# A change to a kernel

A Trainium2 kernel in raw Bass. Each change is traced through the code before it is run; then its result is given, and at the end why.

## The inputs

From the reference program:

~~~python
D_MODEL = 1024
BATCH = 1
SEQ = 128
DEPTH = 4
DEC_BATCH = 1
DEC_SEQ = 256
PAST_LEN = 128
GRID_W = 64
N_MIXERS = 3
N_GMLP_LAYERS = (DEPTH + 2) // 3
N_SSD_LAYERS = (DEPTH + 1) // 3
N_HGRN_LAYERS = DEPTH // 3
ALPHA = (2.0 * DEPTH) ** 0.25
BETA = (8.0 * DEPTH) ** -0.25
LN_EPS = 1e-5
GMLP_CHUNK = 128
GMLP_WIDTH = 2 * D_MODEL
GMLP_GROUPS = 8
GMLP_GROUP_DIM = GMLP_WIDTH // GMLP_GROUPS
SSD_INNER = 2 * D_MODEL
SSD_HEADDIM = 64
SSD_HEADS = SSD_INNER // SSD_HEADDIM
SSD_GROUPS = 4
SSD_STATE = 128
SSD_CONV = 3
SSD_CHUNK = 128
SSD_CONV_DIM = SSD_INNER + 2 * SSD_GROUPS * SSD_STATE
SSD_IN_DIM = SSD_INNER + SSD_CONV_DIM + 2 * SSD_HEADS
HGRN_HEADS = 8
HGRN_KDIM = 128
HGRN_VDIM = D_MODEL // HGRN_HEADS
HGRN_KW = HGRN_HEADS * HGRN_KDIM
HGRN_VW = HGRN_HEADS * HGRN_VDIM
HGRN_CHUNK = 64
HGRN_IN_DIM = 3 * HGRN_KW + 2 * HGRN_VW
N_EXPERTS = 16
N_EXPERT_GROUPS = 4
EXPERTS_PER_GROUP = N_EXPERTS // N_EXPERT_GROUPS
TOP_K = 2
D_EXPERT = 256
~~~

The reference program's inputs, by name, type and shape:

~~~text
x_prompt: float32 [1, 128, 1024]
x_sample: float32 [1, 256, 1024]
state_ssd: float32 [1, 1, 2, 32, 64, 128]
state_hgrn: float32 [1, 1, 2, 8, 128, 128]
c: float32 [1, 1024]
c_ctx: float32 [1024]
w_mod: float32 [4, 1024, 6144]
b_mod: float32 [4, 6144]
ln_g: float32 [4, 2, 1024]
ln_b: float32 [4, 2, 1024]
gmlp_w_in: float32 [2, 1024, 4096]
gmlp_ln_g: float32 [2, 2048]
gmlp_ln_b: float32 [2, 2048]
gmlp_w_s: float32 [2, 8, 128, 128]
gmlp_b_s: float32 [2, 8, 128]
gmlp_w_out: float32 [2, 2048, 1024]
ssd_w_in: float32 [1, 1024, 5184]
ssd_conv_w: float32 [1, 3, 3072]
ssd_conv_b: float32 [1, 3072]
ssd_dt_bias: float32 [1, 2, 32]
ssd_a_log: float32 [1, 2, 32]
ssd_d_skip: float32 [1, 32]
ssd_norm_g: float32 [1, 2048]
ssd_w_out: float32 [1, 2048, 1024]
hgrn_w_in: float32 [1, 1024, 5120]
hgrn_lb_logits: float32 [4, 2, 1024]
hgrn_norm_g: float32 [1, 128]
hgrn_w_out: float32 [1, 1024, 1024]
moe_w_router: float32 [1024, 16]
moe_b_router: float32 [16]
moe_w_gu: float32 [4, 16, 1024, 512]
moe_w_down: float32 [4, 16, 256, 1024]
~~~

## The kernel

This version passes the check below. Parts that the changes do not touch are left out, as marked.

~~~python
import math
from contextlib import ExitStack
import concourse.bass as bass
import numpy as np
from concourse import mybir
F32 = mybir.dt.float32
F32R = mybir.dt.float32r
U32 = mybir.dt.uint32
I32 = mybir.dt.int32
BF16 = mybir.dt.bfloat16
ALU = mybir.AluOpType
ACT = mybir.ActivationFunctionType
AX = mybir.AxisListType
P = 128
# ... lines 15 to 17 left out
T = LC + LS
NT = T // P
# ... lines 20 to 29 left out
HH = 8
LEVELS = 7
# ... lines 32 to 96 left out
    slots, fills, before, held, count, narrow, i = [], [], [], {}, [0] * RING, 0, 0
# ... lines 98 to 121 left out
def trunk(nc, A, O):
# ... lines 123 to 135 left out
    with ctx:
# ... lines 137 to 161 left out
        ident = fixed("ident", [P, P])
# ... lines 163 to 256 left out
        hq = ar("hq", [P, HH, T], F32, 0)
        span = HH * T
        hk_flat = ar("hk", [P, 2 * span + P], F32, 12)
        hf_flat = ar("hf", [P, 2 * span + P], F32, 36)
        hk, hf = [a[:, 0:2 * span].rearrange("p (d h t) -> p d h t", d=2, h=HH) for a in (hk_flat, hf_flat)]
        hoh = ar("hoh", [P, HH, T], F32R, 12)
        hol = ar("hol", [P, HH, T], F32R, 24)
        hv = ar("hv", [P, NT, D], F32, 60)
        lvl = ar("lvl", [P, LEVELS, P], U32, 72)
        uws = [ar("uw0", [P, 2, T], F32, 76), ar("uw1", [P, 2, T], F32, 79), ar("uw2", [P, 2, T], F32, 85.75)]
        att = yr("att", [P, T], F32, 10)
        hs0 = yr("hs0", [P, 2, HH, P], F32, 0)
# ... lines 269 to 277 left out
        hrt = ar("hrt", [P, NT, HH], F32, 83)
        hrr = ar("hrr", [P, NT, HH], F32, 83.25)
        ps = ctx.enter_context(nc.psum_tensor("ps", [P, 8, 512], F32))
        def bank(b):
            return ps[:, b, 0:T]
        raw_in = [sem(f"raw_in{i}") for i in range(RING)]
        hst_out = [sem(f"hst_out{d}") for d in range(2)]
        names = """cols_in x_in consts_set hi_ready lo_ready sub_done w_sub wq_ready mac_step pe_mod_used mod_row mod_summed mod_read cond_ready
# ... lines 286 to 294 left out
            hgrn_in q_evac f_act k_ready f_ln scan_ready vi_evac u_sub u_exp uw_ready lv_done lv_read
            kh_exp kh_ready khT_done khT_read hst_done hs1_ready qe_exp qe_ready o_done o_read
            hms_done hstd rr_ready bc_done g_evac hg_act gated hon_ready hoh_ready hol_ready hmask_set conv_pad st_out edec_ready lb_act lb_vec""".split()
        S = {n: sem(n) for n in names}
# ... lines 299 to 302 left out
        def _(sp):
            def load(c, src):
# ... lines 305 to 316 left out
                fill(c, src)
            def fill(c, src):
                dst = ring[:, slot_of[c], :].rearrange("p (k n) -> p k n", k=src.shape[1])
                sp.dma_start(dst, src).then_inc(raw_in[slot_of[c]], 16)
# ... lines 321 to 335 left out
            for j in range(START_MODS):
                load_mod(0, j // 2 + MOD_GROUP * (j % 2))
                if j == 3:
                    sp.dma_start(x[:, :, :], A["x_t"]).then_inc(S["x_in"], 16)
                    sp.dma_start(h32[:, :, 0:LS], A["pos_t"]).then_inc(S["x_in"], 16)
                    sp.dma_start(ident[:, :], A["masks"][:, 0:P]).then_inc(S["x_in"], 16)
                    sp.dma_start(le0[:, :], A["masks"][:, P:2 * P]).then_inc(S["const_in"], 16)
                    sp.dma_start(wrt[:, :, :], A["w_router"].rearrange("(k p) e -> p k e", p=P)).then_inc(S["router_in"], 16)
            for l in range(DEPTH):
# ... lines 345 to 380 left out
                else:
# ... lines 382 to 384 left out
                    sp.dma_start(lvl[:, :, :], A["levels"]).then_inc(S["hgrn_in"], 16)
# ... lines 386 to 397 left out
                for what, j in moe_order(l):
# ... lines 399 to 401 left out
                    w, e = divmod(j, EG)
# ... lines 403 to 406 left out
                    one = slice(w * EG + e, w * EG + e + 1) if w < NG else bass.ds(first[w] + e, 1)
# ... lines 408 to 412 left out
            for d in range(2):
                sp.wait_ge(hst_out[d], 16 * HH)
# ... lines 415 to 425 left out
        def toks(t):
            return slice(t * P, (t + 1) * P)
        def act_ssd(act, l, feed):
            for j in range(24):
# ... lines 430 to 443 left out
                if j == 3:
                    act.wait_ge(S["acs_done"], 3)
                    act.activation(acst[:, :, :].rearrange("p t n -> p (t n)"), bank(6), ACT.Copy).then_inc(S["dt_act"], 1)
# ... lines 447 to 457 left out
            for n in range(15):
                act.wait_ge(S["xpose_done"], n + 1)
                t, g = divmod(n, 5)
                dst = xt[:, t, g * 512:(g + 1) * 512] if g < 4 else bt[:, t, :]
                act.activation(dst, ps[:, 4 + n % 4, :], ACT.Copy).then_inc(S["xpose_read"], 1)
            for g in range(SG_):
                act.wait_ge(S["cb_done"], g + 1)
                act.activation(cb[:, :, :].rearrange("p t n -> p (t n)"), bank(6 + g % 2), ACT.Copy).then_inc(S["cb_read"], 1)
# ... lines 466 to 494 left out
            for j in range(17):
                if j % 2 == 0 and j < 8:
                    feed(sb((l, "z"), SCAN_Z + j // 2) + 3)
                if j % 2 == 0 and 2 <= j < 10:
# ... lines 499 to 502 left out
                    act.activation(szt[:, f % 2, :], bank(f % 4), ACT.Silu).then_inc(S["z_act"], 1)
# ... lines 504 to 512 left out
            act.activation(srr[:, :], bank(6), ACT.Sqrt, bias=eps[:, 0:1], scale=0.5).then_inc(S["rms_std"], 1)
            for m in range(8):
                feed(sb((l, "out"), 2 * m + 2) + 3)
        def pool_ssd(pool, l, feed):
            pool.memset(stg[:, :, :], 0.0).then_inc(S["conv_pad"], 1)
            feed(sb((l, "z")) + 3)
            for u in range(24):
                if (u % 6) // 2:
# ... lines 521 to 524 left out
                    pool.tensor_tensor(e, e,
                                       bc[:, 4 + g, toks(t)].unsqueeze(1).to_broadcast([P, 8, P]), ALU.mult).then_inc(S["ce_ready"], 1)
                if u % 6 and z_of(u - 1) is not None:
                    feed(sb((l, "z"), z_of(u - 1)) + 3)
            for j in range(16):
                feed(sb((l, "z"), min(SCAN_Z + j // 2, 15)) + 3)
                pool.wait_ge(S["syh_ready"], j + 1)
                pool.tensor_tensor(syl[:, j, :], sgy[:, j % 2, :], syh[:, j, :].bitcast(F32), ALU.subtract).then_inc(S["syl_ready"], 1)
        def pe_ssd(pe, l, claim, release, full, by_token, out_tiles, product, row_blocks, full_block):
# ... lines 534 to 536 left out
            def dt_block(k):
                w = slice(k * P + 64, (k + 1) * P)
                for t in range(NT):
                    o = ps[:, 4, t * 64:(t + 1) * 64]
                    pe.matmul(o, hh[:, k, toks(t)], whi[:, (nth[s] + 1) % SPL, w], start=(k + t == 0), stop=False)
                    pe.matmul(o, hl[:, k, toks(t)], whi[:, (nth[s] + 1) % SPL, w], start=False, stop=False)
                    ins = pe.matmul(o, hh[:, k, toks(t)], wlo[:, (nth[s] + 1) % SPL, w], start=False, stop=(k == KD - 1 and t == NT - 1))
                return ins
            first = [(0, dt_block, 2)]
            for j in range(2):
                pe.wait_ge(S["lo_ready"], nth[sb((l, "xs"), j)] + 1)
                claim(j, "stage_ready", j + 1)
                first.append((j, full_block(sb((l, "xs"), j), bank(j)), 1))
            row_blocks(l, *first)
            for j in range(24):
                s = sb((l, "xs"), j)
                pe.wait_ge(S["lo_ready"], nth[s] + 1)
                if j >= 2:
                    claim(j % 4, "stage_ready", j + 1)
                    full(s, bank(j % 4), hh, hl)
# ... lines 557 to 568 left out
                if j == 2:
                    pe.wait_ge(S["dt_vec"], 4)
                    claim(6, "dt_vec", 5)
                    for t in range(NT):
                        for o in (0, 64):
                            ins = pe.matmul(ps[o:o + 64, 6, toks(t)], acs[:, t, :], ident[:, :], start=True, stop=True)
                    ins.then_inc(S["acs_done"], 1)
            pe.wait_ge(S["dt_act"], 5)
            for n in range(15):
                t, g = divmod(n, 5)
                pe.wait_ge(S["xbc_ready"], 4 * g + 4)
                claim(4 + n % 4, "xpose_read", n + 1)
                for i in range(4):
                    src = xs[:, 4 * g + i, toks(t)] if g < 4 else bc[:, i, toks(t)]
                    ins = pe.transpose(ps[:, 4 + n % 4, i * P:(i + 1) * P], src, ident[:, :])
                ins.then_inc(S["xpose_done"], 1)
            pe.wait_ge(S["xbc_ready"], 24)
            def sums(u, first):
                t, h0 = (u % 6) // 2, (u // 6) * 8 + (u % 2) * 4
                for d in range(2):
                    for r in range(4):
                        h = d * 32 + h0 + r
                        ins = pe.matmul(ps[:, 2 * (u % 2) + d, r * P:(r + 1) * P], pick[:, h:h + 1].to_broadcast([P, P]),
# ... lines 592 to 600 left out
            def differ(u):
# ... lines 602 to 604 left out
                for d in range(2):
                    b = ps[:, 2 * (u % 2) + d, :].rearrange("p (r n) -> p r n", r=4)
                    c = d * 32 + h0
                    pe.matmul(b, acst[:, t, :], drop[:, c:c + 4].unsqueeze(2).to_broadcast([P, 4, P]), start=True, stop=False)
                    pe.matmul(b, ident_r[:, :], lim_r[:, d, :].unsqueeze(1).to_broadcast([P, 4, P]), start=False, stop=False)
                sums(u, False).then_inc(S["diff_done"], 1)
            def z_half(f, part):
# ... lines 612 to 615 left out
                for k in range(4 * part, 4 * part + 4):
                    w = slice(k * P, (k + 1) * P)
                    ins = product(bank(4 + f % 2), whi[:, nth[s] % SPL, w], wlo[:, nth[s] % SPL, w], hh[:, k, :], hl[:, k, :],
# ... lines 619 to 621 left out
            for g in range(SG_):
# ... lines 623 to 625 left out
                for t in range(NT):
                    ins = pe.matmul(ps[:, 6 + g % 2, toks(t)], bc[:, g, toks(t)], bc[:, 4 + g, toks(t)], start=True, stop=True)
# ... lines 628 to 642 left out
                for u in range(6 * g, 6 * g + 6):
# ... lines 644 to 659 left out
                    for r in range(4):
                        o = ps[64 * (r % 2):64 * (r % 2) + 64, 6 + u % 2, (r // 2) * P:(r // 2 + 1) * P]
                        hc = slice((4 * q + r) * SP_, (4 * q + r + 1) * SP_)
# ... lines 663 to 671 left out
            def squares(j):
                pe.wait_ge(S["gsq_ready"], j + 1)
                pe.matmul(bank(6), mean_d[:, :], ssq[:, j % 2, :], start=(j == 0),
                          stop=(j == 15)).then_inc(S["rms_done"], 1)
            claim(6, "rms_std", 1)
            for j in range(16):
                if j % 2 == 0 and j < 8:
# ... lines 679 to 682 left out
                    full(s, bank(f % 4), hh, hl)
# ... lines 684 to 688 left out
        def dve_ssd(dve, l, link, start_residual, residual, out_chunk_mods, mod_take):
            w3 = lambda n: dtw[:, n, :].rearrange("p (t h) -> p t h", t=NT)
            dve.wait_ge(S["sub_done"], nth[sb((l, "dt"))] + 2)
            link(dve.tensor_tensor(w3(0), ps[:, 4, 0:NT * 64].rearrange("p (t h) -> p t h", t=NT),
                                   c_("dtb", 0, 64).unsqueeze(1).to_broadcast([P, NT, 64]), ALU.add))
# ... lines 694 to 699 left out
            link(dve.tensor_tensor(dtw[:, 5, :], dtw[:, 2, :], dtw[:, 5, :], ALU.subtract))
# ... lines 701 to 705 left out
            dve.scalar_tensor_tensor(out=dta[:, :, :], in0=dt[:, :, :], scalar=-1.0,
                                     in1=ea[:, :].unsqueeze(1).to_broadcast([P, NT, 64]), op0=ALU.mult,
# ... lines 708 to 710 left out
            dve.tensor_tensor(dend[:, :, :].rearrange("p t h -> p (t h)"), ps[:, 5, 0:NT * 64],
                              acs[:, :, :].rearrange("p t h -> p (t h)"), ALU.subtract).then_inc(S["dt_vec"], 1)
# ... lines 713 to 716 left out
            link(dve.tensor_copy(ident_r[:, :], ident[:, :]))
            link(dve.tensor_tensor(pick[:, :], ident[:, 0:64], ident[:, 64:P], ALU.add))
            link(dve.tensor_scalar(drop[:, :], pick[:, :].bitcast(F32), -1.0, None, ALU.mult))
            for j in range(24):
                if j == 3:
                    dve.wait_ge(S["dt_act"], 6)
                    dve.tensor_tensor(acst[64:P, :, :].rearrange("p t n -> p (t n)"), bank(6)[64:P, :],
                                      acst[64:P, :, :].rearrange("p t n -> p (t n)").bitcast(F32), ALU.subtract).then_inc(S["dt_vec"], 1)
# ... lines 725 to 732 left out
            heads = lambda a, t, d, g: a[:, t, d * 32 + 8 * g:d * 32 + 8 * g + 8].unsqueeze(2).to_broadcast([P, 8, SP_])
            by_head = lambda a: a.rearrange("p (h w) -> p h w", w=SP_)
            def y_out(u):
                t, g, q = (u % 6) // 2, u // 6, u % 2
                dve.wait_ge(S["ydone"], u + 1)
                for i in range(2):
                    f = 4 * g + 2 * q + i
                    ins = dve.scalar_tensor_tensor(out=xs[:, f, toks(t)], in0=xs[:, f, toks(t)], scalar=c_("dskip", f),
# ... lines 741 to 796 left out
            for m in range(KD):
                out_chunk_mods(l, m, 1)
                dve.wait_ge(S["sub_done"], nth[sb((l, "out"), 2 * m + 1)] + 1)
                link(dve.tensor_tensor(sout[:, m % 2, :], bank(m % 4), srr[:, :], ALU.mult))
# ... lines 801 to 803 left out
        def act_hgrn(act, l, feed):
# ... lines 805 to 807 left out
            for j in range(8):
# ... lines 809 to 811 left out
                act.activation(hq[:, j, :], bank(j % 4), ACT.Copy).then_inc(S["q_evac"], 1)
            for j in range(16):
# ... lines 814 to 816 left out
                act.activation(hk[:, j // 8, j % 8, :], bank(j % 4), ACT.Sigmoid).then_inc(S["f_act"], 1)
# ... lines 818 to 828 left out
            def head_over(h):
                act.wait_ge(S["o_done"], h + 1)
                act.activation(hq[:, h, :], bank(2), ACT.Copy)
                act.activation(hk[:, 1, h, :], bank(2), ACT.Square).then_inc(S["o_read"], 1)
            def key_decay(h, i):
# ... lines 834 to 838 left out
                act.activation(hkh[:, n % 2, :], hf[:, d, h, toks(t)], ACT.Exp, scale=-1.0,
# ... lines 840 to 852 left out
                act.wait_ge(S["stout_read"], 2 * SG_ + 2 * h + j + 1)
                act.dma_start(O["n_hgrn"][:, j, h, :], hsto[j][:, :]).then_inc(hst_out[j], 16)
            for i in range(4):
                key_decay(0, i)
            state_out(0, 0)
            state_out(0, 1)
            for h in range(HH):
                more = h + 1 < HH
                for j in range(LEVELS):
# ... lines 862 to 868 stand in the diff
                            act.wait_ge(S["sub_done"], nth[sb((l, "g"), h - 1)] + 1)
                            act.activation(hf[:, 0, h - 1, :], bank(GATE_BANK), ACT.Copy).then_inc(S["g_evac"], 1)
                        state_decay(h)
                    if j < 4 and more:
                        key_decay(h + 1, j)
                    if j == 2:
                        if h:
                            head_over(h - 1)
                        act.activation(hqe[:, :, :], hf[:, :, h, LC:T], ACT.Exp).then_inc(S["qe_exp"], 1)
# ... lines 878 to 881 left out
            for j in range(HH - 1):
                act.activation(hf[:, 0, j, :], hf[:, 0, j, :], ACT.Silu).then_inc(S["hg_act"], 1)
            head_over(HH - 1)
            act.wait_ge(S["hms_done"], 1)
            act.activation(hrt[:, :, :], ps[:, 2, SUM_COL:SUM_COL + NT * HH].rearrange("p (t h) -> p t h", h=HH), ACT.Sqrt, bias=eps[:, 0:1],
                           scale=1.0 / P).then_inc(S["hstd"], 1)
            act.wait_ge(S["sub_done"], nth[sb((l, "g"), HH - 1)] + 1)
            act.activation(hf[:, 0, HH - 1, :], bank(GATE_BANK), ACT.Silu).then_inc(S["hg_act"], 1)
            for d in range(2):
                act.wait_ge(hst_out[d], 16 * HH)
            for j in range(HH):
# ... lines 893 to 899 left out
        def halves(a, j):
            return a.rearrange("p (b two n) -> p b two n", two=2, n=1 << j)
        def two_rows(a, start, stride):
            return a[:, start:start + 2 * stride].rearrange("p (two y) -> p two y", two=2)
        def blocks(a, x, j):
            return a[:, :, x:x + T].rearrange("p two (b x) -> p b two x", x=2 << j)[:, :, :, 0:1 << j]
        def paired(a, h, j):
            return blocks(two_rows(a, 0, span + (1 << j)), h * T, j)
        def crossed(h, j):
            hw = 1 << j
            start = max(0, (h + 1) * T + 2 * hw - span)
            return blocks(two_rows(hf_flat, start, span - hw)[:, ::-1, :], h * T + hw - start, j)
        def border(h, j, rev=False):
            a = two_rows(hf_flat, 0, span + 1)
            a = a[:, ::-1, :] if rev else a
            a = a[:, :, h * T + (1 << j) - 1:(h + 1) * T:2 << j].rearrange("p two b -> p b two")
# ... lines 916 to 923 stand in the diff
            pool.memset(hmask[:, :].rearrange("p (t n) -> p t n", t=NT)[:, :, 0:1], 0.0).then_inc(S["hmask_set"], 1)
            feed(sb((l, "g")) + 3)
# ... lines 926 to 936 stand in the diff
                h, j = divmod(n, LEVELS)
# ... lines 938 to 944 stand in the diff
                    pool.tensor_tensor(hqe[:, :, :], hqe[:, :, :], hq[:, h, LC:T].unsqueeze(1).to_broadcast([P, 2, LS]),
                                       ALU.mult).then_inc(S["qe_ready"], 1)
                if h and j == LEVELS - 1:
                    feed(sb((l, "g"), h) + 3)
            for j in range(8):
                pool.wait_ge(S["hoh_ready"], j + 1)
                pool.tensor_tensor(hol[:, j, :], hon[:, j % 2, :], hoh[:, j, :].bitcast(F32), ALU.subtract).then_inc(S["hol_ready"], 1)
        def pe_hgrn(pe, l, claim, release, full, by_token, out_tiles, mod_sum, product, row_blocks, full_block):
            first = []
            for part, n, name in (("q", 8, "q_evac"), ("f", 16, "f_act")):
                for j in range(n):
# ... lines 956 to 958 left out
                    if part == "q" and j < 4:
                        first.append((max(0, j - 1), full_block(s, bank(j)), 1))
                        if j == 3:
                            row_blocks(l, *first)
                    else:
                        full(s, bank(j % 4), hh, hl)
# ... lines 965 to 979 left out
            def gate_step(h, k):
# ... lines 981 to 985 left out
                w = slice(k * P, (k + 1) * P)
                ins = product(bank(GATE_BANK), whi[:, nth[s] % SPL, w], wlo[:, nth[s] % SPL, w], hh[:, k, :], hl[:, k, :], k == 0, k == KD - 1)
                if k == KD - 1:
                    ins.then_inc(S["sub_done"], 1)
            def square_sums(h):
                pe.wait_ge(S["o_read"], h + 1)
                for t in range(NT):
                    c = SUM_COL + t * HH + h
                    ins = pe.matmul(ps[:, 2, c:c + 1], hk[:, 1, h, toks(t)], ones[:, 0:1], start=True, stop=True)
                if h == HH - 1:
                    ins.then_inc(S["hms_done"], 1)
            def turn(h, i):
# ... lines 998 to 1001 left out
                pe.transpose(ps[:, 4 + n % 2, 0:P], hkh[:, n % 2, :], ident[:, :]).then_inc(S["khT_done"], 1)
            def state(h, i):
                n, (t, d) = 4 * h + i, STATES[i]
                pe.wait_ge(S["khT_read"], n + 1)
                if i >= 2:
                    pe.wait_ge(S["stout_read"], 2 * SG_ + 2 * h + i - 1)
                elif h:
                    pe.wait_ge(S["hs1_ready"], 2 * h - 1 + i)
# ... lines 1010 to 1016 stand in the diff
                    pe.wait_ge(S["o_read"], h)
                hc = slice(h * P, (h + 1) * P)
                for t in range(NT):
                    o = ps[:, 2, toks(t)]
                    ins = pe.matmul(o, hv[:, t, hc], att[:, toks(t)], start=True, stop=(t == 0))
                    if t:
                        pe.matmul(o, hs0[:, 0, h, :] if t == 1 else hs1[:, 0, :], hqe[:, 0, toks(t - 1)], start=False, stop=False)
                        ins = pe.matmul(o, hs1[:, 1, :] if t == 1 else hs0[:, 1, h, :], hqe[:, 1, toks(t - 1)], start=False, stop=True)
                ins.then_inc(S["o_done"], 1)
            for i in range(4):
                turn(0, i)
                if i:
                    state(0, i - 1)
# ... lines 1030 to 1043 stand in the diff
                    output(h - 1)
                gate_step(h, j)
                if j == 4 and h:
                    square_sums(h - 1)
                if h + 1 < HH:
                    if 2 <= j <= 5:
                        turn(h + 1, j - 2)
                    if 4 <= j <= 5:
                        state(h + 1, j - 4)
                    if j == 7:
# ... lines 1054 to 1060 stand in the diff
            for h in range(HH):
                claim(h % 4, "hon_ready", h + 1)
                for t in range(NT):
                    ins = pe.matmul(ps[:, h % 4, toks(t)], hrr[:, t, h:h + 1].to_broadcast([P, P]), ident[:, :], start=True, stop=True)
                ins.then_inc(S["bc_done"], 1)
            out_tiles(l, hoh, hol, 1, "hol_ready", 0)
        def dve_hgrn(dve, l, link, start_residual, residual, out_chunk_mods, mod_take, mod_chunk):
            lg = lambda i: c_("lbl", 16 * i, 16)
            e = lambda i: lbt2[:, 16 * i:16 * i + 16]
# ... lines 1070 to 1072 left out
            link(dve.tensor_tensor(lbt2[:, 0:64].rearrange("p (i c) -> p i c", i=DEPTH), c_("lbl", 0, 64).rearrange("p (i c) -> p i c", i=DEPTH),
                                   e(4).unsqueeze(1).to_broadcast([P, DEPTH, 16]), ALU.subtract))
# ... lines 1075 to 1082 left out
            link(dve.tensor_tensor(e(4), e(4), e(0), ALU.subtract))
            link(dve.tensor_scalar(e(5), e(4), -1.0, 1.0, ALU.mult, ALU.add))
            for j in range(16):
# ... lines 1086 to 1090 left out
                f, k = hf[:, j // 8, j % 8, :], hk[:, j // 8, j % 8, :]
# ... lines 1092 to 1102 left out
            def key(h, i):
                n, (t, d) = 4 * h + i, STATES[i]
                dve.wait_ge(S["kh_exp"], n + 1)
                dve.tensor_tensor(hkh[:, n % 2, :], hkh[:, n % 2, :], hk[:, d, h, toks(t)], ALU.mult).then_inc(S["kh_ready"], 1)
            def key_turned(h, i):
                n = 4 * h + i
                dve.wait_ge(S["khT_done"], n + 1)
                if n >= 2:
                    dve.wait_ge(S["hst_done"], n - 1)
                dve.tensor_copy(hkt[:, n % 2, :], ps[:, 4 + n % 2, 0:P]).then_inc(S["khT_read"], 1)
            def carry(h, i):
                t, d = STATES[i]
                dve.wait_ge(S["edec_ready"], 2 * h + i - 1)
                dve.wait_ge(S["hst_done"], 4 * h + i + 1)
# ... lines 1117 to 1165 stand in the diff
                    if 1 <= j <= 4:
                        key(h + 1, j - 1)
                pick(g)
            for j in range(HH):
                if j == HH - 1:
                    dve.wait_ge(S["hstd"], 1)
                    dve.reciprocal(hrr[:, :, :], hrt[:, :, :]).then_inc(S["rr_ready"], 1)
                dve.wait_ge(S["hg_act"], j + 1)
                dve.wait_ge(S["o_read"], j + 1)
                dve.tensor_tensor(hq[:, j, :], hq[:, j, :], hf[:, 0, j, :], ALU.mult).then_inc(S["gated"], 1)
            for j in range(HH):
# ... lines 1177 to 1180 left out
                dve.scalar_tensor_tensor(out=hon[:, j % 2, :], in0=hq[:, j, :], scalar=c_("hng", 0), in1=bank(j % 4), op0=ALU.mult,
# ... lines 1182 to 1184 left out
            for m in range(KD):
                out_chunk_mods(l, m, 2)
                dve.wait_ge(S["sub_done"], nth[sb((l, "out"), m)] + 1)
                residual(l, m, bank(m % 4), 16)
# ... lines 1189 to 1211 left out
        def _(act):
# ... lines 1213 to 1222 left out
            def layer_norm(q, last=False):
# ... lines 1224 to 1227 left out
                act.activation(std[:, :], bank(5), ACT.Sqrt, bias=eps[:, 0:1]).then_inc(S["std_ready"], 1)
# ... lines 1229 to 1238 left out
            def gmlp(l):
# ... lines 1240 to 1253 left out
                for j in range(16):
# ... lines 1255 to 1259 left out
                    act.activation(gu[:, j % 4, :], bank(j % 4), ACT.Gelu).then_inc(S["u_evac"], 1)
# ... lines 1261 to 1328 left out
        def _(pool):
            fed = [0]
            def low(n):
                s0 = order_of[n]
                pool.wait_ge(S["hi_ready"], n + 1)
                pool.tensor_tensor(split_sub(wlo, s0), raw_sub(s0), split_sub(whi, s0).bitcast(F32),
                                   ALU.subtract).then_inc(S["lo_ready"], 1)
# ... lines 1336 to 1340 left out
            def hidden_low(n):
                for k in range(KD):
                    pool.wait_ge(S["hh_ready"], 8 * n + k + 1)
                    pool.tensor_tensor(hl[:, k, :], h32[:, k, :], hh[:, k, :].bitcast(F32),
                                       ALU.subtract).then_inc(S["hl_ready"], 1)
            def gmlp(l):
                u = l // 3
                for j in range(16):
                    feed(min(sb((l, "u"), j) + 6, sb((l, "u"), 15) + 3))
                    pool.wait_ge(S["sh_ready"], 16 * u + j + 1)
                    pool.tensor_tensor(gsl[:, j, :], gs32[:, j % 2, :], gsh[:, j, :].bitcast(F32),
                                       ALU.subtract).then_inc(S["sl_ready"], 1)
# ... lines 1353 to 1368 left out
            pool.tensor_tensor(below[:, :], le0[:, :], ident[:, :], ALU.subtract).then_inc(S["below_set"], 1)
# ... lines 1370 to 1382 left out
        def _(pe):
# ... lines 1384 to 1392 left out
            def full(s0, out, rhi, rlo, k0=0, first=True, last=True, arrives=None):
                for k in range(KD):
                    w = slice(k * P, (k + 1) * P)
# ... lines 1396 to 1400 left out
            def by_token(s0, outs, arrives=None):
                pair = lambda w, k: w[:, nth[s0] % SPL:nth[s0] % SPL + 2, k * P:(k + 1) * P]
                outs = [o.rearrange("p (a n) -> p a n", a=2) for o in outs]
                for k in range(KD):
                    if arrives is not None:
                        pe.wait_ge(S["hl_ready"], 8 * arrives + k + 1)
                    for t in range(NT):
                        tk = slice(t * P, (t + 1) * P)
# ... lines 1409 to 1421 left out
            def full_block(s0, out):
                def block(k):
                    w = slice(k * P, (k + 1) * P)
                    return product(out, whi[:, nth[s0] % SPL, w], wlo[:, nth[s0] % SPL, w], hh[:, k, :], hl[:, k, :], k == 0, k == KD - 1)
                return block
            def token_block(s0, outs):
                pair = lambda w, k: w[:, nth[s0] % SPL:nth[s0] % SPL + 2, k * P:(k + 1) * P]
                outs = [o.rearrange("p (a n) -> p a n", a=2) for o in outs]
                def block(k):
                    for t in range(NT):
                        pe.matmul(outs[t], hh[:, k, toks(t)], pair(whi, k), start=(k == 0), stop=False)
                        pe.matmul(outs[t], hl[:, k, toks(t)], pair(whi, k), start=False, stop=False)
                        ins = pe.matmul(outs[t], hh[:, k, toks(t)], pair(wlo, k), start=False, stop=(k == KD - 1))
                    return ins
                return block
            def mod_sum(group, columns=range(2 * KD)):
# ... lines 1438 to 1440 left out
                for c in columns:
                    j, v = divmod(c, 2)
# ... lines 1443 to 1455 left out
            def mod_turn(group):
                pe.wait_ge(S["mod_row"], PE_GROUPS.index(group) + 1)
                claim(7, "mod_read", group + 1)
                for j in range(KD):
                    ins = pe.transpose(ps[:, 7, 2 * j:2 * j + 2], mrow[0:2, j * P:(j + 1) * P], ident[0:2, 0:2])
                ins.then_inc(S["mod_summed"], 1)
            def mean_step(q, k):
# ... lines 1463 to 1465 left out
                ins = pe.matmul(bank(6), mean_d[:, :], y[:, k, :], start=(k == 0), stop=(k == KD - 1))
                if k == KD - 1:
                    ins.then_inc(S["mean_done"], 1)
            def variance(q, group=None):
                claim(5, "std_ready", q + 1)
                for k in range(3):
# ... lines 1472 to 1477 left out
                    ins = pe.matmul(bank(5), mean_d[:, :], sq[:, k, :], start=(k == 0), stop=(k == 2))
                ins.then_inc(S["var_done"], 1)
            def out_tiles(l, rhi, rlo, halves, ready, count):
                q = 2 * l
                for m in range(KD):
                    claim(m % 4, "y_ready", 8 * q + m + 1)
                    for h in range(halves):
                        s = sb((l, "out"), halves * m + h)
                        pe.wait_ge(S["lo_ready"], nth[s] + 1)
                        full(s, bank(m % 4), rhi, rlo, 8 * h, h == 0, h == halves - 1, None if m else (ready, count + 8 * h))
# ... lines 1488 to 1492 left out
            def gmlp(l):
# ... lines 1494 to 1514 left out
                for j in range(16):
# ... lines 1516 to 1518 left out
                    full(s, bank(j % 4), hh, hl)
# ... lines 1520 to 1534 left out
            def experts(l):
# ... lines 1536 to 1538 left out
                def to_tokens(half):
                    for t in range(NT):
                        i = NT * half + t
                        claim(i % 4, "tlo_ready", 2 * NT * l + i + 1)
                        for k in range(4):
                            ins = pe.transpose(ps[:, i % 4, k * P:(k + 1) * P], h32[:, 4 * half + k, toks(t)], ident[:, :])
# ... lines 1545 to 1548 left out
                for k in range(KD):
                    pe.wait_ge(S["h32_ready"], 8 * q + k + 1)
                    for t in range(NT):
                        ins = pe.matmul(ps[:, 4 + t, 0:NE], h32[:, k, toks(t)], wrt[:, k, :], start=(k == 0), stop=(k == KD - 1))
# ... lines 1553 to 1586 left out
                pe.matmul(bank(6), ones[:, :], dslot[:, :, :].rearrange("p t n -> p (t n)"), start=True, stop=True).then_inc(S["srow_done"], 1)
# ... lines 1588 to 1590 left out
                def hidden_over(s):
# ... lines 1592 to 1596 left out
                    for i in range(2):
                        ins = pe.transpose(ps[:, 2, (s % 2) * DE + i * P:(s % 2) * DE + (i + 1) * P], hid[:, s % 2, i * P:(i + 1) * P], ident[:, :])
                    ins.then_inc(S["hidt_done"], 1)
                def gate_up(s):
                    w, e = divmod(s, EG)
# ... lines 1602 to 1611 left out
                def down(s):
                    w, e = divmod(s, EG)
# ... lines 1614 to 1634 left out
                for m in range(KD):
                    claim(m % 3, "y_ready", 8 * q + m + 1)
                    for w in range(NW):
                        if m == 0:
                            pe.wait_ge(S["olo_ready"], 2 * (NW * l + w + 1))
                        pe.matmul(bank(m % 3), ohi[:, w, m * P:(m + 1) * P], back[:, w, :], start=(w == 0), stop=False)
                        ins = pe.matmul(bank(m % 3), olo[:, w, m * P:(m + 1) * P], back[:, w, :], start=False, stop=(w == NW - 1))
# ... lines 1642 to 1666 left out
        def _(dve):
# ... lines 1668 to 1688 left out
            def mod_take(group):
                l, g = divmod(group, 6)
                dve.wait_ge(S["mod_summed"], group + 1)
                dve.tensor_tensor(mods[:, l % 2, 8 * g:8 * g + 8, :], ps[:, 7, 0:16].rearrange("p (j c) -> p j c", c=2),
                                  c_("bmod", 48 * l + 8 * g, 8).unsqueeze(2).to_broadcast([P, 8, 2]), ALU.add).then_inc(S["mod_read"], 1)
# ... lines 1694 to 1697 left out
            def prepare_scale(l, which):
                par, sc, sh = (l % 2, 32, 24) if which == 0 else ((l + 1) % 2, 8, 0)
                dve.wait_ge(S["mod_read"], 6 * l + 5 + (6 if which else 0))
                g = c_("lng", (2 * l + which) * 8, 8).unsqueeze(2).to_broadcast([P, KD, 2])
                b = c_("lnb", (2 * l + which) * 8, 8).unsqueeze(2).to_broadcast([P, KD, 2])
# ... lines 1703 to 1706 left out
            def modulate(src, k):
                for c, a, b in SEGS:
                    ins = dve.tensor_scalar(h32[:, k, a:b], src[:, k, a:b], cmod[:, 0, k, c:c + 1], cmod[:, 1, k, c:c + 1],
                                            ALU.mult, ALU.add)
                ins.then_inc(S["h32_ready"], 1)
            def layer_norm(q, last=False):
# ... lines 1713 to 1716 left out
                for j in range(4):
                    dve.tensor_tensor(y[:, 2 * j:2 * j + 2, :], y[:, 2 * j:2 * j + 2, :],
                                      bank(6).unsqueeze(1).to_broadcast([P, 2, T]), ALU.subtract).then_inc(S["diff_ready"], 1)
# ... lines 1720 to 1737 left out
            def residual(l, m, src, g_tile):
                for c, a, b in SEGS:
                    ins = dve.scalar_tensor_tensor(out=y[:, m, a:b], in0=src[:, a:b], scalar=mods[:, l % 2, g_tile + m, c:c + 1],
                                                   in1=y[:, m, a:b], op0=ALU.mult, op1=ALU.add)
                ins.then_inc(S["y_ready"], 1)
            def gmlp(l):
# ... lines 1744 to 1755 left out
                for t in range(NT):
                    dve.wait_ge(S["gstd_done"], 3 * u + t + 1)
                    link(dve.reciprocal(grs[:, t, 1:2], grs[:, t, 0:1]))
                    dve.tensor_scalar(gv[:, t, :], gv[:, t, :], gmv[:, t, 0:1], grs[:, t, 1:2], ALU.subtract,
# ... lines 1760 to 1765 left out
                for j in range(16):
# ... lines 1767 to 1770 left out
                    dve.scalar_tensor_tensor(out=gat[:, :].rearrange("p (t n) -> p t n", t=NT),
                                             in0=bank(4 + j % 2).rearrange("p (t n) -> p t n", t=NT),
                                             scalar=c_("glng", 16 * u + j),
                                             in1=gct[:, j % 2, :].unsqueeze(1).to_broadcast([P, NT, P]),
# ... lines 1775 to 1782 left out
                for m in range(KD):
                    out_chunk_mods(l, m, 1)
                    dve.wait_ge(S["sub_done"], nth[sb((l, "out"), 2 * m + 1)] + 1)
                    residual(l, m, bank(m % 4), 16)
                    for group in sums_after(l, m):
                        mod_take(group)
            def route(l):
# ... lines 1790 to 1795 left out
                link(dve.tensor_tensor(v(1), v(0), c_("brout", 0, 16).unsqueeze(1).to_broadcast([P, NT, NE]), ALU.add))
# ... lines 1797 to 1800 left out
                def first_max(src, tmp, key, n, out):
                    wide = lambda a: a.unsqueeze(2).to_broadcast([P, NT, n])
                    link(dve.tensor_reduce(one(tmp), src, AX.X, ALU.max))
                    link(dve.tensor_tensor(out, src, wide(one(tmp)), ALU.is_equal))
                    link(dve.tensor_tensor(out, out, c_(key, 0, n).unsqueeze(1).to_broadcast([P, NT, n]), ALU.mult))
# ... lines 1806 to 1818 left out
                link(dve.tensor_tensor(row(2), row(1), row(0), ALU.subtract))
                link(dve.scalar_tensor_tensor(out=row(2), in0=row(2), scalar=float(P), in1=gover[:, :], op0=ALU.mult, op1=ALU.add))
                link(dve.scalar_tensor_tensor(out=sv(3), in0=rank, scalar=P - 0.5, in1=row(2).unsqueeze(1).to_broadcast([P, NT, NG]),
                                              op0=ALU.is_gt, op1=ALU.mult))
                link(dve.tensor_tensor(sv(3), sv(3), rank, ALU.add))
                link(dve.tensor_tensor(sv(3), sv(3), gbase[:, :].unsqueeze(1).to_broadcast([P, NT, NG]), ALU.add))
# ... lines 1825 to 1833 left out
                dve.tensor_tensor(dslot[:, :, :], ident[:, :].unsqueeze(1).to_broadcast([P, NT, P]),
                                  slot[:, :].unsqueeze(2).to_broadcast([P, NT, P]), ALU.mult).then_inc(S["dslot_ready"], 1)
# ... lines 1836 to 1854 left out
                dve.tensor_tensor(cw8[:, :, EG:2 * EG], sv(6), cw8[:, :, 0:EG].bitcast(F32), ALU.subtract).then_inc(S["cw_ready"], 1)
            def tokens_low(l, i):
                dve.wait_ge(S["thi_ready"], 2 * NT * l + i + 1)
                a = slice((i // NT) * 512, (i // NT) * 512 + 512)
                dve.tensor_tensor(tlo[:, i % NT, a], ps[:, i % 4, :], thi[:, i % NT, a].bitcast(F32), ALU.subtract).then_inc(S["tlo_ready"], 1)
            def experts(l):
# ... lines 1861 to 1867 left out
                dve.tensor_copy(srow[:, :], bank(6)).then_inc(S["srow_ready"], 1)
                dve.wait_ge(S["cws_ready"], l + 1)
                def window_low(w):
                    for h in range(2):
                        dve.wait_ge(S["ohi_ready"], 2 * (NW * l + w) + h + 1)
                        dve.tensor_tensor(olo[:, w, 512 * h:512 * h + 512], ps[:, OUT_BANKS[w % 2][h], :],
                                          ohi[:, w, 512 * h:512 * h + 512].bitcast(F32), ALU.subtract).then_inc(S["olo_ready"], 1)
# ... lines 1875 to 1948 left out
def kernel(**inputs):
# ... lines 1950 to 1962 left out
    mask, levels = masks()
# ... lines 1964 to 1988 left out
~~~

## The check

Each version is built for the chip and then run in the instruction-level simulator with its race detector on. The run must end, and the outputs must be finite and agree with the reference within bounds. A version can fail by a data race, a semaphore race, a deadlock, NaN or inf, wrong values, a read of memory that it has not written, or a refusal by the build. The simulator fills memory that was never written with NaN and refuses most reads of bytes that still belong to an earlier tile. The race detector takes semaphore waits and drains, with what follows from them, as order. Queue order serves between TensorE's matmuls and transposes, except in the row-tile case below; on another engine it does not order a compute instruction's write after an earlier compute instruction's read, whatever the distance. It also counts as data races, when nothing orders them, two engines on one PSUM bank and 32-partition quadrant, reads included; two matmuls from different row tiles of one tiling mode into one bank and quadrant; and two Pool instructions in which different Q7 cores both read or both write the same 16 partitions, the cores being counted from each operand's start partition. A wait on an engine's compute instruction covers its earlier compute instructions. Most reads of SBUF or PSUM bytes last written under another tensor's name are refused, padding included.

## Change 1, to the kernel above

~~~diff
--- before.py
+++ after.py
@@ -862,7 +862,7 @@
                     n = LEVELS * h + j
                     act.wait_ge(S["u_sub"], n + 1)
                     act.wait_ge(S["w_sub"], n + 1)
-                    uw = uw_slot(HL * h + j + 1)
+                    uw = uw_slot(n)
                     act.activation(uw[:, :, :], uw[:, :, :], ACT.Exp).then_inc(S["u_exp"], 1)
                     if j == 0:
                         if h:
@@ -916,8 +916,13 @@
             return a.unsqueeze(3).to_broadcast([P, T // (2 << j), 2, 1 << j])
         HL = LEVELS + 1
         NS = HH * HL
-        def uw_slot(n):
-            return uws[n % 3]
+        JOINT = 3
+        def uw_slot(m):
+            return uws[m % 3]
+        def step_of(m):
+            return HL * (m // LEVELS) + m % LEVELS
+        def pick_of(g):
+            return (HL - JOINT + 1) * (g // HL) + max(0, g % HL - JOINT + 1)
         def pool_hgrn(pool, l, feed):
             pool.memset(hmask[:, :], 1.0).then_inc(S["hmask_set"], 1)
             pool.wait_ge(S["hmask_set"], 1)
@@ -926,11 +931,10 @@
             pool.wait_ge(S["scan_ready"], 16)
             pool.wait_ge(S["q_evac"], 8)
             def decay(n):
-                h, j = divmod(n, LEVELS)
-                g = HL * h + j + 1
-                if g >= 3:
-                    pool.wait_ge(S["lv_done"], g - 2)
-                out = uw_slot(g)[:, 1, :].rearrange("p (b two x) -> p b two x", two=2, x=1 << j)
+                h, j = n // LEVELS, LEVELS - 1 - n % LEVELS
+                if n >= 3:
+                    pool.wait_ge(S["lv_done"], step_of(n - 3) + 1)
+                out = uw_slot(n)[:, 1, :].rearrange("p (b two x) -> p b two x", two=2, x=1 << j)
                 pool.tensor_tensor(out, crossed(h, j), border(h, j, True), ALU.subtract).then_inc(S["w_sub"], 1)
             decay(0)
             for n in range(LEVELS * HH):
@@ -938,7 +942,7 @@
                 if n + 1 < LEVELS * HH:
                     decay(n + 1)
                 pool.wait_ge(S["u_exp"], n + 1)
-                W = uw_slot(HL * h + j + 1)[:, 1, :]
+                W = uw_slot(n)[:, 1, :]
                 pool.tensor_tensor(W, W, hq[:, h, :], ALU.mult).then_inc(S["wq_ready"], 1)
                 if j == 4:
                     pool.wait_ge(S["qe_exp"], h + 1)
@@ -1010,7 +1014,7 @@
                 pe.matmul(ps[:, 6 + n % 2, 0:P], hkt[:, n % 2, :], hv[:, t, h * P:(h + 1) * P], start=True,
                           stop=True).then_inc(S["hst_done"], 1)
             def output(h):
-                pe.wait_ge(S["lv_read"], HL * (h + 1))
+                pe.wait_ge(S["lv_read"], pick_of(HL * (h + 1)))
                 pe.wait_ge(S["qe_ready"], h + 1)
                 pe.wait_ge(S["hs1_ready"], 2 * h + 2)
                 if h:
@@ -1030,14 +1034,21 @@
             state(0, 3)
             for n in range(NS):
                 h, j = divmod(n, HL)
-                pe.wait_ge(S["uw_ready"], n + 1)
-                if j:
-                    pe.wait_ge(S["wq_ready"], LEVELS * h + j)
-                if n >= 2:
-                    pe.wait_ge(S["lv_read"], n - 1)
-                for t in range(NT):
-                    rhs = uw_slot(n)[:, 1, toks(t)] if j else hq[:, h, toks(t)]
-                    ins = pe.matmul(ps[:, n % 2, toks(t)], uw_slot(n)[:, 0, toks(t)], rhs, start=True, stop=True)
+                if j < LEVELS:
+                    pe.wait_ge(S["uw_ready"], LEVELS * h + j + 1)
+                    pe.wait_ge(S["wq_ready"], LEVELS * h + j + 1)
+                    U, W = uw_slot(LEVELS * h + j)[:, 0, :], uw_slot(LEVELS * h + j)[:, 1, :]
+                if pick_of(n) >= 2 and not 0 < j < JOINT:
+                    pe.wait_ge(S["lv_read"], pick_of(n) - 1)
+                width = P >> j if j < JOINT else P
+                for c in range(0, T, width):
+                    t, r = divmod(c, P)
+                    o, cut = ps[r:r + width, pick_of(n) % 2, c:c + width], slice(c, c + width)
+                    if j < LEVELS:
+                        ins = pe.matmul(o, U[:, cut], W[:, cut], start=True, stop=True)
+                    else:
+                        pe.matmul(o, hk[:, 0, h, cut], hq[:, h, cut], start=True, stop=False)
+                        ins = pe.matmul(o, hk[:, 1, h, cut], hq[:, h, cut], start=False, stop=True)
                 ins.then_inc(S["lv_done"], 1)
                 if j == 0 and h:
                     state(h, 3)
@@ -1054,7 +1065,7 @@
                         state(h + 1, 2)
             output(HH - 1)
             square_sums(HH - 1)
-            for b, v in ((0, ("lv_read", 64)), (1, ("lv_read", 64)), (2, ("hstd", 1)), (3, ("hg_act", HH)),
+            for b, v in ((0, ("lv_read", pick_of(NS))), (1, ("lv_read", pick_of(NS))), (2, ("hstd", 1)), (3, ("hg_act", HH)),
                          (4, ("khT_read", 32)), (5, ("khT_read", 32)), (6, ("hs1_ready", 16)), (7, ("hs1_ready", 16))):
                 release[b] = (S[v[0]], v[1])
             pe.wait_ge(S["rr_ready"], 1)
@@ -1117,49 +1128,50 @@
                 dve.scalar_tensor_tensor(out=hs1[:, d, :], in0=hs0[:, d, h, :], scalar=hed[:, d:d + 1], in1=ps[:, 6 + i % 2, 0:P],
                                          op0=ALU.mult, op1=ALU.add).then_inc(S["hs1_ready"], 1)
             def produce(g):
-                h, j = divmod(g, HL)
-                if j:
-                    if g >= 3:
-                        dve.wait_ge(S["lv_done"], g - 2)
-                    out = uw_slot(g)[:, 0, :].rearrange("p (b two x) -> p b two x", two=2, x=1 << (j - 1))
-                    dve.tensor_tensor(out, border(h, j - 1), paired(hf_flat, h, j - 1), ALU.subtract).then_inc(S["u_sub"], 1)
+                h, j = g // LEVELS, LEVELS - 1 - g % LEVELS
+                if g >= 3:
+                    dve.wait_ge(S["lv_done"], step_of(g - 3) + 1)
+                out = uw_slot(g)[:, 0, :].rearrange("p (b two x) -> p b two x", two=2, x=1 << j)
+                dve.tensor_tensor(out, border(h, j), paired(hf_flat, h, j), ALU.subtract).then_inc(S["u_sub"], 1)
             def complete(g):
-                h, j = divmod(g, HL)
-                out = uw_slot(g)[:, 0, :]
-                if j:
-                    dve.wait_ge(S["u_exp"], LEVELS * h + j)
-                    out = out.rearrange("p (b two x) -> p b two x", two=2, x=1 << (j - 1))
-                    dve.tensor_tensor(out, out, paired(hk_flat, h, j - 1), ALU.mult).then_inc(S["uw_ready"], 1)
-                else:
-                    if g >= 3:
-                        dve.wait_ge(S["lv_done"], g - 2)
-                    dve.tensor_tensor(out, hk[:, 0, h, :], hk[:, 1, h, :], ALU.add).then_inc(S["uw_ready"], 1)
+                h, j = g // LEVELS, LEVELS - 1 - g % LEVELS
+                out = uw_slot(g)[:, 0, :].rearrange("p (b two x) -> p b two x", two=2, x=1 << j)
+                dve.wait_ge(S["u_exp"], g + 1)
+                dve.tensor_tensor(out, out, paired(hk_flat, h, j), ALU.mult).then_inc(S["uw_ready"], 1)
             a3 = att[:, :].rearrange("p (t n) -> p t n", t=NT)
             def pick(g):
                 h, j = divmod(g, HL)
+                if j < JOINT - 1:
+                    return
                 dve.wait_ge(S["lv_done"], g + 1)
-                dve.wait_ge(S["lv_read"], g)
-                src = bank(g % 2).rearrange("p (t n) -> p t n", t=NT)
-                if j == 0:
+                dve.wait_ge(S["lv_read"], pick_of(g))
+                src = bank(pick_of(g) % 2).rearrange("p (t n) -> p t n", t=NT)
+                if j == JOINT - 1:
                     if h:
                         dve.wait_ge(S["o_done"], h)
-                    ins = dve.tensor_tensor(a3, src, ident[:, :].unsqueeze(1).to_broadcast([P, NT, P]), ALU.mult)
+                    ins = dve.tensor_copy(a3, src)
                 else:
-                    ins = dve.copy_predicated(a3, lvl[:, j - 1, :].unsqueeze(1).to_broadcast([P, NT, P]), src)
+                    mask = lvl[:, LEVELS - 1 - j, :] if j < LEVELS else ident[:, :].bitcast(U32)
+                    ins = dve.copy_predicated(a3, mask.unsqueeze(1).to_broadcast([P, NT, P]), src)
                 ins.then_inc(S["lv_read"], 1)
             for i in range(4):
                 key(0, i)
                 key_turned(0, i)
+            produce(0)
             produce(1)
             complete(0)
             for g in range(NS):
                 h, j = divmod(g, HL)
-                if g + 2 < NS:
-                    produce(g + 2)
-                if g + 1 < NS:
-                    complete(g + 1)
-                if j in (1, 2):
-                    carry(h, j + 1)
+                m = LEVELS * h + j
+                if j < LEVELS:
+                    if m + 2 < LEVELS * HH:
+                        produce(m + 2)
+                    if m + 1 < LEVELS * HH:
+                        complete(m + 1)
+                if j in (2, 3):
+                    if h:
+                        dve.wait_ge(S["o_done"], h)
+                    carry(h, j)
                 if h + 1 < HH:
                     if 3 <= j <= 6:
                         key_turned(h + 1, j - 3)
~~~

### Trace

1. Diff in order.
 - ACT: `uw_slot(n)` replaces `uw_slot(HL*h+j+1)`.
 - Helpers: `JOINT = 3`, `step_of`, `pick_of`.
 - Pool `decay`: reversed levels, new slots and `lv_done` wait. The `W` slot follows.
 - PE `output`: `lv_read` target.
 - PE loop: `uw_ready`/`wq_ready` counts, PSUM banks 0/1, blocks of width 128, 64 and 32, and a diagonal step reading `hk` and `hq`.
 - `release`: banks 0/1.
 - DVE: `produce`, `complete`, `pick`, prologue, and `carry` at j=2,3 with an `o_done` wait.

2. Indices. `step_of(m) = 8*(m//7) + m%7` gives 0→0, 6→6, 7→8, 55→62. `pick_of(g) = 6*(g//8) + max(0, g%8-2)` gives 0,0,0,1,2,3,4,5 in head 0, 6 at g=8 and 48 at g=64. Each head makes six picks (j=2 to 7), 48 in all. `release` therefore asks for 48 and the increments reach it.

3. Slots. Does a reused `uws[m % 3]` meet a live reader? Product m=3 waits `lv_done` >= step_of(0)+1 = 1; m=10 waits step_of(7)+1 = 9; m=55 waits step_of(52)+1 = 60, after matmul step 59. Pool's `decay` has the same wait. ACT waits `u_sub` and `w_sub` n+1, DVE's `complete` and Pool's `W` wait `u_exp` n+1, and PE waits `uw_ready` and `wq_ready` at 7h+j+1. All use slot 7h+j. This closes.

4. First use of `uw0`'s second half is now `decay(0)`, earlier than before. It comes after Pool's `scan_ready` 16 and `q_evac` 8. `uw0` spans 76 to 79, clear of `lvl` (72 to 75.5), `hv` (60 to 72) and `uw1`. `produce(0)` fills half 0 and `decay(0)` half 1, all T columns each, before ACT reads both. Tensors at that offset in the omitted lines cannot be checked.

5. Values. Is the joint PSUM block right without masks? Step j=0 has half-width 64 and writes 128x128 blocks, correct where key and query lie in different 64-halves. Step j=1 (half-width 32) overwrites the 64-wide diagonal blocks; step j=2 (16) overwrites the 32-wide ones. What stays wrong lies inside 16-wide diagonal blocks. Masks `lvl[6-j]` for j=3..6 are levels 3,2,1,0, matching `LEVELS-1-g%LEVELS`. `ident` then fills the diagonal; 1.0 bitcast to U32 is nonzero. The old pairing was `lvl[:, j-1]` with `paired(.., j-1)`, so mask i goes with half-width 1<<i. Every entry gets its level.

6. Diagonal: `hk[:,0]` times `hq` starts and `hk[:,1]` times `hq` accumulates, equal to the old sum. The next block's `start=True` clears the bank's bits, but the previous pair is complete by then, and the Trainium skill's PSUM page says only bits are cleared, not data. Joint blocks all use start=True and overwrite.

7. Are narrow outputs legal? K is 128 every time, so the row tile is always the first; column starts are 0/64 for M=64 and 0/32/64/96 for M=32. The skill's TensorE page allows output starts at 0/32/64/96. Overwrites within the bank are TensorE after TensorE with no change of row tile, ordered by the queue. fp32 outputs at partition 64 already occur in `acs_done`'s matmuls.

8. Banks 0/1. Step j=0 of head h uses pick 6h in bank 0 and waits `lv_read` >= 6h-1; the last pick in bank 0 was 6h-2, whose increment gives 6h-1. Step j=3 uses bank 1 and waits 6h, which covers pick 6h-1. Steps j=1,2 follow j=0 with no read between. DVE's first read waits `lv_done` g+1 at j=2, then PE moves to the other bank. For h=0 the `uw_ready` 1 wait now also follows ACT's exp, hence ACT's earlier evacuations. No collision.

9. `att` and `hs1`. `output(h-1)` reads both at PE step (h,0). DVE's copy to `att` at (h,2) waits `o_done` h. `carry(h,2)` now precedes that pick, but has its own `o_done` h wait. `output(h-1)` waits `lv_read` pick_of(8h)=6h, i.e. after the diagonal pick. ACT's `head_over` overwrites `hq` and `hk[:,1,h]` only after `o_done` h+1, later than PE's diagonal reads. Later `hoh`/`hol` writes over `hk` follow the norm stage. Ordered.

10. Deadlock. `complete(m+1)` at DVE (h,j) now needs `u_exp` 7h+j+2, so ACT must have finished its side work of level j, one level further than before.
 - Level 0: `g_evac` needs `gate_step(h-1,7)` at PE (h-1,7), whose `lv_read` 6h-2 exists already.
 - Level 2: `head_over(h-1)` needs `output(h-1)` at PE (h,0). Its `lv_read` 6h, `hs1_ready` 2h and `qe_ready` h all come from head h-1. A `hkh` reuse wait on `turn(h+1,0)` at PE (h,2) would need `complete(7h+2)` and `key(h+1,0)`, both from DVE (h,1).
 - Level 3: `turn(h+1,1)` at PE (h,3) needs `complete(7h+3)` and `key(h+1,1)` from DVE (h,2), and `lv_read` 6h.

11. `state(h+1,0)` at PE (h,4) needs `key_turned(h+1,0)` from DVE (h,3) and `hs1_ready` 2h+1 from DVE (h,2); `state(h+1,1)` at (h,5) needs DVE (h,4) and (h,3). ACT's `state_out` calls stand in omitted lines after the j==2 block; at level 5 or later they are satisfiable by this order. An earlier level would be tight, and no printed line shows one. DVE's `carry(h,2)` waits on `o_done` h, already reachable from step 10.

12. Ends. `produce(0)` and `produce(1)` have no slot wait; at m=54 no product 56 is made, and at m=55 neither call runs. Last pick g=63 has `lv_done` 64, with `lv_read` reaching 48. At j=7 of head h-1 nothing is produced, but `complete(7h)` ran at j=6, so PE (h,0) is fed.

13. Weighing: the riskiest new access is the unmasked overwrite of nested blocks in one bank followed by the plain copy to `att`; `lv_done` g+1 at j=2 and TensorE queue order close it. The remaining doubt is the tightened ACT/DVE lockstep where lines are omitted. No printed line yields a fault, so the forecast is a pass.

Verdict before the run: it passes the check (chance of passing: 80 in 100).

### Result

The version passed the check. It also gave the right result on a Trainium2 chip.

## Why change 1 passed

A near version failed with a data race:

~~~text
RaceCondition: Single-core race (core 0)
WRITE(hs1_163) without proper synchronization with prior op READ(hs1_163) which is PE instruction #6067, but this WRITE is only synchronized with PE instructions through #6060.
Prior Instruction I-12855 :  PE Matmult out=[dt.float32@ps_set+1280:[[4096, 128], [1, 128]]] in=[dt.float32@hqe_160_set+128:[[512, 128], [1, 128]], dt.float32@hs1_163_set:[[256, 128], [1, 128]]] start_tensor_calc=False stop_tensor_calc=False tile_size=(128, 128) tile_position=(0, 0) 
[cut]
~~~

From that version to this one:

~~~diff
--- before.py
+++ after.py
@@ -1169,6 +1169,8 @@
                     if m + 1 < LEVELS * HH:
                         complete(m + 1)
-                if j in (1, 2):
-                    carry(h, j + 1)
+                if j in (2, 3):
+                    if h:
+                        dve.wait_ge(S["o_done"], h)
+                    carry(h, j)
                 if h + 1 < HH:
                     if 3 <= j <= 6:
~~~

The easiest place to break is `hs1`. PE's `output(h - 1)` reads `hs1[:, 0, :]` and `hs1[:, 1, :]`, and DVE's `carry(h, 2)` and `carry(h, 3)` overwrite them. Before the change, `pick` at j=0 ran `dve.wait_ge(S["o_done"], h)` ahead of both carries, at j=1 and 2. The change moves that wait to `if j == JOINT - 1`, which is j=2, and `pick(g)` comes last in the DVE trip. Even `carry(h, 2)` at j=2 precedes it, and the new `if h: dve.wait_ge(S["o_done"], h)` in front of the carry states the order. The move from j=1 to j=2 gives the order as well: `complete(7h+3)` in the same trip waits for `u_exp` 7h+4, and ACT issues that exp after `head_over(h - 1)`, which waits for `o_done` h.

The near version has `if j in (1, 2): carry(h, j + 1)` and no such wait. Its message shows a write of `hs1` ordered with PE only through #6060, while the read is #6067. That read has output offset 1280 = 2*512 + 256, so bank 2 with t=2, and `hs1` at offset 0. This is the `hs1[:, 0, :]` matmul of `output`. The instruction numbers fit `carry(h, 2)` at j=1 as the writer. Its `hst_done` wait covers only `state(h, 2)`, which PE issues at j=7 of the previous head, and `produce(7h+3)` in the same DVE trip waits for `lv_done` 8h+1, the last matmul of PE step (h,0). If that matmul is #6060, `state(h, 3)` is #6061 and the `hs1[:, 0, :]` matmul for t=2 is the sixth of `output(h - 1)`, #6067. The rule comes from the check: only semaphore waits and drains, with what follows from them, order engines here.

The trace in hindsight. The forecast was right. Step 9 decided it: "`carry(h,2)` now precedes that pick, but has its own `o_done` h wait" names a protection that the near version lacks; the later place of the carry, behind `complete(7h+3)`, is a second one that the trace does not mention. Step 13 named the nested-block overwrite as the riskiest access, while the near failure lies in the hazard of step 9. Recounted: `step_of(52)+1` is 60, picks per head are 6 and 48 in all, and `complete(m + 1)` at DVE (h,j) needs `u_exp` 7h+j+2. Steps 4 and 11 left open other tensors at the slot's offset and the place of the `state_out` calls, both in left-out lines. The pass settles that no deadlock or refused access arises there in the simulated run; the correct chip run is separate evidence.

To carry over. When a change skips or delays a step that holds a semaphore wait, list every later write on that engine that relied on the wait, such as `carry` behind `pick`, and check that each still has it or its own wait ahead of it.
